# A change to a kernel

A Trainium2 kernel in Tile for eight cores. Each change is traced through the code before it is run; then its result is given, and at the end why.

## The inputs

From the reference program:

~~~python
D_MODEL = 2048
BATCH = 1
SEQ = 1024
DEPTH = 1
CHUNK = 64
MIX_WIDTH = D_MODEL
ATT_WIDTH = MIX_WIDTH // 2
HG_WIDTH = MIX_WIDTH - ATT_WIDTH
ATT_HEAD_DIM = 128
ATT_HEADS = ATT_WIDTH // ATT_HEAD_DIM
ATT_LEFT_CHUNKS = 8
ATT_BAND = ATT_LEFT_CHUNKS + 1
MAX_REL = 128
HG_EXPAND = 128
HG_HEADS = HG_WIDTH // HG_EXPAND
HG_KDIM = HG_EXPAND
HG_FDIM = HG_HEADS * HG_KDIM
HG_VDIM = HG_WIDTH // HG_HEADS
IN_SPLITS = (ATT_WIDTH, ATT_WIDTH, ATT_WIDTH, ATT_WIDTH, HG_FDIM, HG_FDIM, HG_WIDTH, HG_WIDTH)
IN_COLS = sum(IN_SPLITS)
EPS = 1e-6
kernel_name = "hymba_chunkattn_hgrn2_adaln_block"
_drawn_inputs = setup_float32
def setup_float32(seed: int = 0) -> dict:
    key = jax.random.key(0)
    ks = jax.random.split(key, 16)
    D = D_MODEL
    f32 = jnp.float32
    nrm = lambda k, s: jax.random.normal(k, s, f32)
    return {
        "x": nrm(ks[0], (BATCH, SEQ, D)),
        "c": nrm(ks[1], (BATCH, D)),
        "norm_g": 1.0 + 0.1 * nrm(ks[2], (DEPTH, D)),
        "w_ada": nrm(ks[3], (DEPTH, D, 3 * D)) * D ** -0.5,
        "b_ada": 0.01 * nrm(ks[4], (DEPTH, 3 * D)),
        "w_in": nrm(ks[5], (DEPTH, D, IN_COLS)) * D ** -0.5,
        "q_norm_g": 1.0 + 0.1 * nrm(ks[6], (DEPTH, ATT_HEAD_DIM)),
        "k_norm_g": 1.0 + 0.1 * nrm(ks[7], (DEPTH, ATT_HEAD_DIM)),
        "rel_bias": 0.5 * nrm(ks[8], (DEPTH, ATT_HEADS, 2 * MAX_REL + 1)),
        "lower_bounds": nrm(ks[9], (DEPTH + 1, HG_FDIM)),
        "hg_norm_g": 1.0 + 0.1 * nrm(ks[10], (DEPTH, HG_VDIM)),
        "w_out": nrm(ks[11], (DEPTH, MIX_WIDTH, D)) * MIX_WIDTH ** -0.5,
    }
def setup_float32(seed=0):
    import zlib
    import numpy as np
    out = dict(_drawn_inputs(seed))
    spreads = {}
    factors = {'b_ada': 5.985, 'q_norm_g': 8.0, 'k_norm_g': 8.0, 'rel_bias': 3.522, 'lower_bounds': 2.916}
    for name, (base, spread) in spreads.items():
        noise = np.random.default_rng([zlib.crc32(name.encode()), seed]).standard_normal(out[name].shape)
        drawn = base * np.exp(spread * noise) if base else spread * noise
        out[name] = __import__('jax').numpy.asarray(drawn.astype(out[name].dtype))
    for name, factor in factors.items():
        out[name] = (out[name] * factor).astype(out[name].dtype)
    return out
def setup_inputs():
    return {k: jnp.asarray(v).astype(jnp.bfloat16) for k, v in setup_float32(0).items()}
~~~

## The kernel

This version passes the check below. Parts that the changes do not touch are left out, as marked.

~~~python
import numpy as np
from concourse import bass, mybir
from concourse.libnrt import PhysicalAddress, get_dma_mask_from_physical, logical_to_physical_core_id
AF = mybir.ActivationFunctionType
ALU = mybir.AluOpType
BF = mybir.dt.bfloat16
F32 = mybir.dt.float32
U8 = mybir.dt.uint8
# ... lines 9 to 20 stand in the diff
    for l in range(5):
        h = 1 << l
        t = np.array([c for c in range(128) if (c // h) % 2 == 1])[None, :]
        ok = (s // (2 * h) == t // (2 * h)) & ((s // h) % 2 == 0)
        m[:, l] = np.tile(ok.astype(np.uint8), (1, 4))
    return m.reshape(128, 5 * 256)
def kernel(tc, ins, outs):
    import ml_dtypes
    nc = tc.nc
    out = outs[0]
    x = ins["x"][0]
    w_in = ins["w_in"][0]
    w_ada = ins["w_ada"][0]
    w_out = ins["w_out"][0]
    groups = [list(range(8))]
    SYNC = mybir.DependencyInfo(mybir.DependencyClass.Sync, mybir.DependencyReason.DATA)
    mask_dram = nc.inline_tensor(_level_masks(), name="lvl_masks")
    ident_dram = nc.inline_tensor(np.eye(128).astype(ml_dtypes.bfloat16), name="ident_c")
    fscr = nc.dram_tensor("bias_scr", [768], BF, kind="Internal")
    ET = mybir.EngineType
    def dep(inst, on, kind=SYNC):
        tc.add_manual_dep(inst.ins, on.ins.name, kind, reason="load behind this instruction")
    def store(cc, sem, dst, src, t0, n):
        flat = dst[:].rearrange("p r n c -> p r (n c)")
        for arm in tc.SwitchCoreId([ET.Pool, ET.SP], n=256):
# ... lines 46 to 49 left out
            masks = [get_dma_mask_from_physical(p, phys[0]) for p in phys]
            if rank:
                cc.remote_dma(flat[:, rank], src[:].rearrange("p n c -> p (n c)"), remote_sem=sem, pid=to.pnc, routing_id=to.rid, dma_engine_mask=masks[rank])
            else:
                cc.wait_entry_barrier(synchronizes=[flat])
                cc.wait_inc(sem, sum(m.bit_count() for m in masks[1:]), acquire=[flat])
                view = out[0].rearrange("(t p) (r c) -> p r t c", p=128, r=8)[:, :, t0:t0 + n, :]
                nc.sync.dma_start(out=view[:, 0], in_=src[:])
                for u in range(n):
                    nc.sync.dma_start(out=view[:, 1:8, u], in_=dst[:, 1:8, u])
# ... lines 60 to 238 stand in the diff
            nc.vector.tensor_scalar(lbt[:, 1:2], lbt[:, 0:1], -0.25, 0.25, op0=ALU.mult, op1=ALU.add)
            nc.vector.tensor_scalar(lbt[:, 2:3], lbt[:, 0:1], 0.25, 0.75, op0=ALU.mult, op1=ALU.add)
# ... lines 241 to 281 stand in the diff
                for c in range(4):
                    nc.tensor.matmul(G[:, c, :], lhsT=d["kb"][:, c * 128:(c + 1) * 128], rhs=d["qb"][:, c * 128:(c + 1) * 128], start=True, stop=True)
                nc.vector.tensor_tensor(d["At"][:], G[:], ident[:].unsqueeze(1).to_broadcast([128, 4, 128]), op=ALU.mult)
            def level(s, l):
                d = H[s]
                q, P, kk, At, Sf = d["q"], d["P"], d["kk"], d["At"], d["Sf"]
                h = 1 << l
                m = HT // (2 * h)
                X = wp.tile([128, HT], BF, name="X", bufs=3)
                nc.gpsimd.tensor_tensor(g4(X, h)[:, :, 0, :], g4(kk, h)[:, :, 0, :], g4(Sf, h)[:, :, 0, :], op=ALU.mult)
                nc.vector.tensor_tensor(g4(X, h)[:, :, 1, :], g4(q, h)[:, :, 1, :], g4(P, h)[:, :, 1, :], op=ALU.mult)
                nc.gpsimd.tensor_tensor(g4(Sf, h)[:, :, 0, :], g4(Sf, h)[:, :, 0, :], g4(P, h)[:, :, 1, h - 1:h].to_broadcast([128, m, h]), op=ALU.mult)
                nc.vector.tensor_tensor(g4(P, h)[:, :, 1, :], g4(P, h)[:, :, 1, :], g4(P, h)[:, :, 0, h - 1:h].to_broadcast([128, m, h]), op=ALU.mult)
                G = pw([128, 4, 64])
                for c in range(4):
                    cs = slice(c * 64 // h, (c + 1) * 64 // h)
                    nc.tensor.matmul(G[:, c, :], lhsT=X[:, c * 128:(c + 1) * 128], rhs=g4(X, h)[:, cs, 1, :], start=True, stop=True)
# ... lines 299 to 307 left out
            def finish(s):
# ... lines 309 to 312 left out
                pool_last.append(nc.gpsimd.tensor_tensor(kS[:], d["kk"][:], d["Sf"][:], op=ALU.mult))
# ... lines 314 to 318 left out
            vi = bp.tile([128, 8, 2, 128], BF, name="vi")
            def state(s):
# ... lines 321 to 324 left out
                S = wp.tile([128, 4, 128], F32, name="S", tag="Sf")
                d["S"], d["Sb"] = S, wp.tile([128, 4, 128], BF, name="Sb")
# ... lines 327 to 331 left out
                        nc.vector.scalar_tensor_tensor(S[:, c, :], prev, d["P"][:, c * 128 + 127:c * 128 + 128], pd[:, c, :], op0=ALU.mult, op1=ALU.add)
# ... lines 333 to 338 left out
            norm_last = []
            def rstd(sq):
# ... lines 341 to 343 left out
                nc.scalar.activation(r[:], p[:], AF.Ln, bias=epst[:], scale=1.0 / 128)
                norm_last.append(nc.scalar.activation(r[:], r[:], AF.Exp, scale=-0.5))
                return r
            def hg_out(s):
                d = H[s]
                po = pw([128, 4, 128])
                for c in range(4):
                    inter = d["Sb"][:, c - 1, :] if c else (H[0]["Sb"][:, 3, :] if s else None)
                    nc.tensor.matmul(po[:, c, :], lhsT=vi[:, 4 * s + c, 1, :], rhs=d["At"][:, c, :], start=True, stop=inter is None)
                    if inter is not None:
                        nc.tensor.matmul(po[:, c, :], lhsT=inter, rhs=d["qP"][:, c * 128:(c + 1) * 128], start=False, stop=True)
                d["po"] = po[:].rearrange("p c t -> p (c t)")
                d["sq"] = sumsq(d["po"])
            def hg_norm(s):
                d = H[s]
                r = rstd(d["sq"])
                d["on"] = on = wp.tile([128, HT], F32, name="on")
                nc.vector.scalar_tensor_tensor(on[:], d["po"], ogf[:], r[:], op0=ALU.mult, op1=ALU.mult)
# ... lines 362 to 368 stand in the diff
                j0 = max(0, i_ - 4)
                nk = i_ + 1 - j0
                W = nk * 128
                d["j0"], d["nk"] = j0, nk
                sc = psc.tile([128, 1024], F32, name="sc")
                lq = qT[:, s, c * 128:(c + 1) * 128]
                nc.tensor.matmul(sc[:, 0:min(W, 512)], lhsT=lq, rhs=kTf[:, j0 * 128:j0 * 128 + min(W, 512)], start=True, stop=True)
                if W > 512:
                    nc.tensor.matmul(sc[:, 512:W], lhsT=lq, rhs=kTf[:, j0 * 128 + 512:j0 * 128 + W], start=True, stop=True)
                sb = wp.tile([128, 640], F32, name="sb")
                mx = wp.tile([128, 1], F32, name="mx")
                nc.vector.tensor_tensor_reduce(out=sb[:, 0:W], in0=sc[:, 0:W], in1=bias[:, 640 - W:640], scale=1.0, scalar=-3.0e38, op0=ALU.add, op1=ALU.max, accum_out=mx[:])
                nc.vector.tensor_scalar(mx[:], mx[:], -1.0, None, op0=ALU.mult)
                d["Pm"] = Pm = wp.tile([128, 640], BF, name="Pm", tag="Pm", bufs=3)
                sm = wp.tile([128, 1], F32, name="sm")
                nc.scalar.activation(Pm[:, 0:W], sb[:, 0:W], AF.Exp, bias=mx[:], accum_out=sm[:])
                nc.vector.reciprocal(sm[:], sm[:])
                nc.vector.tensor_scalar(Pm[:, 0:W], Pm[:, 0:W], sm[:], None, op0=ALU.mult)
            def probsT(i_):
                d = A[i_]
                nk = d["nk"]
                pt = pw([128, 5, 128], BF)
                for j in range(nk):
                    nc.tensor.transpose(pt[:, j, :], d["Pm"][:, j * 128:(j + 1) * 128], ident[:])
                d["PT"] = PT = wp.tile([128, 5, 128], BF, name="PT")
                if i_ % 2:
                    nc.vector.tensor_copy(PT[:, 0:nk, :], pt[:, 0:nk, :])
                else:
# ... lines 397 to 402 stand in the diff
                nc.scalar.copy(att[s][:, c, :], pa[:])
            plan = []
            def pump():
                for f in (plan.pop(0) if plan else ()):
                    f()
            def proj(j, s):
                p = pj([128, HT])
                for k in range(16):
                    nc.tensor.matmul(p[:], lhsT=w_sb[:, TS[j], k, :], rhs=rhs(k, s), start=(k == 0), stop=(k == 15))
# ... lines 412 to 428 stand in the diff
            def qk_norm(j, s):
                p, sq = qk[j, s]
                r = rstd(sq)
# ... lines 432 to 444 stand in the diff
            def use_gate():
                pg = pw([128, 256])
                for i in range(2):
                    nc.tensor.matmul(pg[:], lhsT=ones[:], rhs=gd[:, i, :, :].rearrange("p i c -> p (i c)"), start=(i == 0), stop=(i == 1))
                gate = cp.tile([128, 256], F32, name="gate")
# ... lines 450 to 487 stand in the diff
        og = [op.tile([128, 8, n, 256], BF, name=f"og{g}") for g, (t0, n) in enumerate(OUT_GROUPS)]
        with tc.collective(replica_groups=groups, shared_outs=[t[:] for t in og], sems=len(og)) as cc:
            osend = [bp.tile([128, n, 256], BF, name=f"osend{g}") for g, (t0, n) in enumerate(OUT_GROUPS)]
            pos = [None] * len(og)
            def part(g, src, kb_):
                tile0, n = OUT_GROUPS[g]
                if kb_:
                    pos[g] = pj([128, n, 256])
                for u in range(n):
                    s, t0 = (tile0 + u) // 4, (tile0 + u) % 4 * 128
                    for r in range(8):
                        nc.tensor.matmul(pos[g][:, u, :], lhsT=src[s][:, r, t0:t0 + 128], rhs=wo[:, kb_ + r, :], start=(kb_ == 8 and u == 0 and r == 0), stop=(kb_ == 0 and u == n - 1 and r == 7))
            def emit(g):
                t0, n = OUT_GROUPS[g]
                nc.vector.tensor_tensor(osend[g][:], pos[g][:], xr[:, t0:t0 + n, :], op=ALU.add)
                store(cc, cc.sems[g], og[g], osend[g], t0, n)
            for kind, g in (("h", 0), ("a", 0), ("h", 1), ("a", 1), ("h", 2), ("a", 2), ("h", 3), ("a", 3), ("h", 4), ("a", 4)):
                if kind == "h":
                    part(g, mixh, 8)
                else:
# ... lines 508 to 514 stand in the diff
~~~

## The check

Each version is built for the chip and then run in the instruction-level simulator with its race detector on. The run must end, and the outputs must be finite and agree with the reference within bounds. A version can fail by a data race, a semaphore race, a deadlock, NaN or inf, wrong values, a read of memory that it has not written, or a refusal by the build. The simulator fills memory that was never written with NaN and refuses most reads of bytes that still belong to an earlier tile. Tile gives a tile its slot at its first write; tiles of one tag take their slots in the order in which the code first writes them, while other ready work may be reordered; a deadlock over slots is found when the kernel is built.

## Change 1, to the kernel above

~~~diff
--- before.py
+++ after.py
@@ -9,12 +9,13 @@
 ALLC = ("core_a", "core_b", "hbm")
 EPS = 1e-6
 NEG = -1.0e30
-PIECES = (1, 1, 2, 4, 4, 4)
+PIECES = (1, 1, 2, 2, 2, 2, 2, 2, 2)
+KS = 10
 HT = 512
-WARM = 7
+WARM = 2
 OUT_GROUPS = ((0, 2), (2, 2), (4, 2), (6, 1), (7, 1))
 def input_shard_spec():
-    return {"rel_bias": (None, ALLC, None), "lower_bounds": (None, ALLC)}
+    return {"rel_bias": (None, ALLC, None), "lower_bounds": (None, ALLC), "w_ada": (None, ALLC, None), "c": (None, ALLC)}
 def _level_masks():
     m = np.zeros((128, 5, 2 * HT // 4), np.uint8)
     s = np.arange(128)[:, None]
@@ -60,179 +61,278 @@
     with (
         tc.sbuf_pool(name="const", bufs=1) as cp,
         tc.sbuf_pool(name="big", bufs=1) as bp,
-        tc.psum_pool(name="pj", bufs=3) as pjp,
+        tc.psum_pool(name="pj", bufs=3, reuse_waits="tile") as pjp,
+        tc.psum_pool(name="pw", bufs=3, reuse_waits="tile") as pwp,
+        tc.psum_pool(name="psc", bufs=1, reuse_waits="tile") as psc,
     ):
         def pj(shape, dt=F32):
             return pjp.tile(shape, dt, name="pj", tag="pj")
+        def pw(shape, dt=F32):
+            return pwp.tile(shape, dt, name="pw", tag="pw")
         hpool = tc.sbuf_pool(name="hpool", bufs=1, side="right")
         hp = hpool.__enter__()
         spool = tc.sbuf_pool(name="start", bufs=1)
         sp = spool.__enter__()
-        spsum = tc.psum_pool(name="pstart", bufs=1)
-        spp = spsum.__enter__()
         pid = nc.sync.partition_id()
-        modg = bp.tile([128, 8, 4], F32, name="modg")
-        hs = [sp.tile([128, n, 128], BF, name=f"hs{i}") for i, n in enumerate(PIECES)]
+        pidv = nc.vector.partition_id()
+        modg = [bp.tile([128, 8, 16], F32, name=f"modg{j}") for j in range(3)]
         hg = [hp.tile([128, 8, n, 128], BF, name=f"hg{i}") for i, n in enumerate(PIECES)]
         mixh = [bp.tile([128, 8, HT], BF, name=f"mixh{s}") for s in range(2)]
         mixa = [bp.tile([128, 8, HT], BF, name=f"mixa{s}") for s in range(2)]
         NP = len(PIECES)
         x_sb = sp.tile([128, 2048], BF, name="x_sb")
-        prm = cp.tile([24, 128], BF, name="prm")
+        xn = sp.tile([128, 16, 128], BF, name="xn")
+        prm = cp.tile([66, 128], BF, name="prm")
         prm2 = cp.tile([5, 128], BF, name="prm2")
         ident = cp.tile([128, 128], BF, name="ident")
         rb = cp.tile([1, 257], BF, name="rb")
-        wss = sp.tile([128, 16, 2, 256], BF, name="wss")
+        wm = [sp.tile([128, 2, 2048], BF, name=f"wm{j}") for j in range(2)]
+        ws = sp.tile([128, 3, KS, 128], BF, name="ws")
         w_sb = bp.tile([128, 6, 16, 128], BF, name="w_sb")
         w_vi = bp.tile([128, 16, 2, 128], BF, name="w_vi")
         masks = cp.tile([128, 5, 256], U8, name="masks")
-        wg = bp.tile([128, 16, 256], BF, name="wg")
+        wg = bp.tile([128, 2, 2048], BF, name="wg")
         wo = bp.tile([128, 16, 256], BF, name="wo")
         xr = bp.tile([128, 8, 256], BF, name="xr")
-        wav = w_ada.rearrange("(k p) (j r c) -> p k j r c", p=128, j=3, r=8)
+        wav = w_ada.rearrange("(k p) (j c) -> p k j c", p=128, j=3)
         wiv = w_in.rearrange("(k p) (j r s) -> p k j r s", p=128, j=8, r=8)
-        TS = {4: 0, 5: 1, 0: 2, 1: 3, 3: 4, 7: 5}
+        TS = {5: 0, 4: 1, 1: 2, 0: 3, 3: 4, 7: 5}
+        PA = (5, 4, 1)
         KT = [(hg[i], u) for i, n in enumerate(PIECES) for u in range(n)]
         def load_w(j, k0, k1):
             ks = slice(k0, k1)
             dst = w_vi[:, ks, 0 if j == 2 else 1, :] if j in (2, 6) else w_sb[:, TS[j], ks, :]
             return nc.sync.dma_start(out=dst, in_=wiv[:, ks, j, bass.ds(pid, 1), :].rearrange("p k r s -> p k (r s)"))
+        def rhs(k, s):
+            t, u = KT[k]
+            return t[:, 4 * s:4 * s + 4, u, :]
+        def lhs(k, r):
+            t, u = KT[k]
+            return t[:, r, u, :]
         with tc.collective(
             replica_groups=groups,
-            shared_outs=[t[:] for t in (modg, *hg, *mixh, *mixa)],
-            sems=1 + NP + 4,
+            shared_outs=[t[:] for t in (*modg, *hg, *mixh, *mixa)],
+            sems=3 + NP + 4,
         ) as cc:
             sems = list(cc.sems)
-            def gather(dst, src, pat):
+            def gather(dst, src, pat, on=None):
                 sem = sems.pop()
                 inc = cc.remote_dma_broadcast_einops(dst, src, remote_sem=sem, repeat=pat)
                 trig = cc.last_trigger
+                if on is not None:
+                    dep(trig, on)
                 cc.wait_inc(sem, inc, acquire=[dst])
                 return trig
-            with tc.manual_schedule(engines={ET.PE, ET.DVE, ET.Activation, ET.SP, ET.Pool}):
-                nc.scalar.preload_act_table_set("exp_and_others")
-                nc.sync.dma_start(out=x_sb[:], in_=x[bass.ds(pid * 128, 128), :])
-                nc.scalar.dma_start(out=ident[:], in_=ident_dram[:, :])
-                nc.scalar.dma_start(out=prm[0:16, :], in_=ins["c"].rearrange("o (a p) -> (o a) p", p=128))
-                for k0, k1 in ((0, 8), (8, 12), (12, 16)):
-                    for j in range(2):
-                        nc.sync.dma_start(out=wss[:, k0:k1, j, :],
-                                          in_=wav[:, k0:k1, j, bass.ds(pid, 1), :].rearrange("p k r c -> p k (r c)"))
-                    if k0 == 0:
-                        nc.sync.dma_start(out=prm[16:22, :], in_=ins["b_ada"].rearrange("o (j r s p) -> o j r s p", j=3, r=8, s=2)[:, :, bass.ds(pid, 1), :, :].rearrange("o j r s p -> j (o r s) p"))
-                        nc.sync.dma_start(out=prm[22:24, :], in_=ins["norm_g"].rearrange("o (r s p) -> o r s p", r=8, s=2)[:, bass.ds(pid, 1), :, :].rearrange("o r s p -> (o r s) p"))
-                for k0, j in ((0, 4), (0, 5), (4, 4), (4, 5), (8, 4)):
-                    load_w(j, k0, k0 + 4)
-                ones = cp.tile([128, 128], BF, name="ones")
-                nc.vector.memset(ones[:], 1.0)
-                epst = cp.tile([128, 1], F32, name="epst")
-                nc.vector.memset(epst[:], EPS)
-                mhalf = cp.tile([128, 1], F32, name="mhalf")
-                nc.vector.memset(mhalf[:], -0.5)
-                misc = spp.tile([128, 512], F32, name="misc")
-                xt = [spp.tile([128, 4, 128], F32, name=f"xt{i}") for i in range(4)]
-                thc = cp.tile([128, 16], F32, name="thc")
-                xsq = sp.tile([128, 2, 1024], BF, name="xsq")
-                ssx = cp.tile([128, 2], F32, name="ssx")
-                nc.scalar.activation(xsq[:, 0, :], x_sb[:, 0:1024], AF.Square, accum_out=ssx[:, 0:1])
-                nc.vector.tensor_tensor_reduce(out=xsq[:, 1, :], in0=x_sb[:, 1024:2048], in1=x_sb[:, 1024:2048], scale=1.0, scalar=0.0, op0=ALU.mult, op1=ALU.add, accum_out=ssx[:, 1:2])
-                rsx = cp.tile([128, 1], F32, name="rsx")
-                nc.vector.tensor_tensor(rsx[:], ssx[:, 0:1], ssx[:, 1:2], op=ALU.add)
-                nc.vector.tensor_scalar(rsx[:], rsx[:], 1.0 / 2048, EPS, op0=ALU.mult, op1=ALU.add)
-                nc.gpsimd.tensor_tensor(rsx[:], rsx[:], mhalf[:], op=ALU.pow)
-                dhi = cp.tile([128, 128], BF, name="dhi")
-                dlo = cp.tile([128, 128], BF, name="dlo")
-                nc.vector.tensor_scalar(dhi[:], ident[:], rsx[:], None, op0=ALU.mult)
-                nc.vector.scalar_tensor_tensor(dlo[:], ident[:], rsx[:], dhi[:], op0=ALU.mult, op1=ALU.subtract)
-                for a in range(16):
+            start = tc.manual_schedule(engines={ET.PE, ET.DVE, ET.Activation, ET.SP, ET.Pool})
+            start.__enter__()
+            nc.scalar.preload_act_table_set("exp_and_others")
+            nc.scalar.dma_start(out=wm[1][:, :, 0:512], in_=wav[:, :, 1, 0:512])
+            nc.scalar.dma_start(out=ident[:], in_=ident_dram[:, :])
+            nc.scalar.dma_start(out=prm[0:2, :], in_=ins["c"].rearrange("o (a p) -> (o a) p", p=128))
+            nc.scalar.dma_start(out=prm[2:50, :], in_=ins["b_ada"].rearrange("o (a p) -> (o a) p", p=128))
+            nc.scalar.dma_start(out=prm[50:66, :], in_=ins["norm_g"].rearrange("o (a p) -> (o a) p", p=128))
+            for i in range(2):
+                nc.sync.dma_start(out=x_sb[:, i * 1024:(i + 1) * 1024], in_=x[bass.ds(pid * 128, 128), i * 1024:(i + 1) * 1024])
+            nc.sync.dma_start(out=wm[1][:, :, 512:1024], in_=wav[:, :, 1, 512:1024])
+            nc.sync.dma_start(out=wm[1][:, :, 1024:2048], in_=wav[:, :, 1, 1024:2048])
+            for j in PA:
+                load_w(j, 0, 2)
+            ones = cp.tile([128, 128], BF, name="ones")
+            nc.vector.memset(ones[:], 1.0)
+            epst = cp.tile([128, 1], F32, name="epst")
+            nc.vector.memset(epst[:], EPS)
+            onef = cp.tile([128, 1], F32, name="onef")
+            nc.vector.memset(onef[:], 1.0)
+            mhalf = cp.tile([128, 1], F32, name="mhalf")
+            nc.vector.memset(mhalf[:], -0.5)
+            xt = [pw([128, 4, 128]) for _ in range(3)]
+            sct = psc.tile([128, 1024], F32, name="sc")
+            xt.append(sct[:, 0:512].rearrange("p (a t) -> p a t", a=4))
+            misc = sct[:, 512:1024]
+            pprm = misc[:, 256:320].bitcast(BF)
+            nc.tensor.transpose(pprm[:, 0:66], prm[0:66, :], ident[0:66, 0:66])
+            prT = cp.tile([128, 66], F32, name="prT")
+            nc.vector.tensor_copy(prT[:], pprm[:, 0:66])
+            thc = cp.tile([128, 2], F32, name="thc")
+            nc.scalar.activation(thc[:], prT[:, 0:2], AF.Tanh, scale=0.5)
+            cact = cp.tile([128, 2], BF, name="cact")
+            nc.vector.scalar_tensor_tensor(cact[:], thc[:], 1.0, prT[:, 0:2], op0=ALU.add, op1=ALU.mult)
+            b8 = cp.tile([128, 48], F32, name="b8")
+            nc.vector.tensor_scalar(b8[:], prT[:, 2:50], 0.125, None, op0=ALU.mult)
+            nc.vector.tensor_scalar(b8[:, 16:32], b8[:, 16:32], 0.125, None, op0=ALU.add)
+            def mod_gemv(w, pm, f0, f1):
+                for f in range(f0, f1):
+                    for k in range(2):
+                        nc.tensor.matmul(pm[:, f:f + 1], lhsT=w[:, k, f * 128:(f + 1) * 128], rhs=cact[:, k:k + 1], start=(f == 0 and k == 0), stop=(f == 15 and k == 1))
+            def mod_send(pm, j):
+                m = cp.tile([128, 16], F32, name=f"msend{j}")
+                return m, nc.vector.scalar_tensor_tensor(m[:], pm, 0.5, b8[:, 16 * j:16 * j + 16], op0=ALU.mult, op1=ALU.add)
+            def mod_sum(j):
+                m = cp.tile([128, 16], F32, name=f"mod{j}")
+                nc.vector.tensor_reduce(out=m[:], in_=modg[j][:].rearrange("p r f -> p f r"), axis=mybir.AxisListType.X, op=ALU.add)
+                return m
+            xsq = sp.tile([128, 2048], BF, name="xsq")
+            ssx = cp.tile([128, 3], F32, name="ssx")
+            nc.scalar.activation(xsq[:, 0:1024], x_sb[:, 0:1024], AF.Square, scale=float(2048 ** -0.5), accum_out=ssx[:, 0:1])
+            nc.vector.tensor_tensor_reduce(out=xsq[:, 1024:1536], in0=x_sb[:, 1024:1536], in1=x_sb[:, 1024:1536], scale=1.0 / 2048, scalar=EPS, op0=ALU.mult, op1=ALU.add, accum_out=ssx[:, 1:2])
+            nc.scalar.activation(xsq[:, 1536:2048], x_sb[:, 1536:2048], AF.Square, scale=float(2048 ** -0.5), accum_out=ssx[:, 2:3])
+            rsx = cp.tile([128, 1], F32, name="rsx")
+            nc.vector.scalar_tensor_tensor(rsx[:], ssx[:, 0:1], ssx[:, 1:2], ssx[:, 2:3], op0=ALU.add, op1=ALU.add)
+            nc.gpsimd.tensor_tensor(rsx[:], rsx[:], mhalf[:], op=ALU.pow)
+            dhi = cp.tile([128, 128], BF, name="dhi")
+            dlo = cp.tile([128, 128], BF, name="dlo")
+            nc.vector.tensor_scalar(dhi[:], ident[:], rsx[:], None, op0=ALU.mult)
+            nc.vector.scalar_tensor_tensor(dlo[:], ident[:], rsx[:], dhi[:], op0=ALU.mult, op1=ALU.subtract)
+            def turn(a0, a1):
+                for a in range(a0, a1):
                     for i, d in enumerate((dhi, dlo)):
                         nc.tensor.matmul(xt[a % 2 + a // 8 * 2][:, a // 2 % 4, :], lhsT=x_sb[:, a * 128:(a + 1) * 128], rhs=d[:], start=(i == 0), stop=(i == 1))
-                pprm = misc[:, 256:288].bitcast(BF)
-                nc.tensor.transpose(pprm[:, 0:24], prm[0:24, :], ident[0:24, 0:24])
-                prT = cp.tile([128, 24], F32, name="prT")
-                nc.vector.tensor_copy(prT[:], pprm[:, 0:24])
-                nc.scalar.activation(thc[:], prT[:, 0:16], AF.Tanh, scale=0.5)
-                cact = cp.tile([128, 16], BF, name="cact")
-                nc.vector.scalar_tensor_tensor(cact[:], thc[:], 1.0, prT[:, 0:16], op0=ALU.add, op1=ALU.mult)
-                pm = misc[:, 0:4]
-                for k in range(16):
-                    for i in range(4):
-                        nc.tensor.matmul(pm[:, i:i + 1], lhsT=wss[:, k, i // 2, (i % 2) * 128:(i % 2) * 128 + 128], rhs=cact[:, k:k + 1], start=(k == 0 and i == 0), stop=(k == 15 and i == 3))
-                msend = cp.tile([128, 4], F32, name="msend")
-                nc.vector.scalar_tensor_tensor(msend[:], pm, 0.5, prT[:, 16:20], op0=ALU.mult, op1=ALU.add)
-                msend_i = nc.vector.scalar_tensor_tensor(msend[:, 2:4], msend[:, 2:4], 1.0, prT[:, 22:24], op0=ALU.add, op1=ALU.mult)
-                gather(modg[:], msend[:], "R p f -> S p R f")
-                dep(load_w(5, 8, 12), msend_i)
-                for i in range(WARM):
-                    nc.tensor.matmul(misc[:], lhsT=x_sb[:, 0:128], rhs=x_sb[:, 0:512], start=True, stop=True)
-                trig = []
-                a = 0
-                for i, n in enumerate(PIECES):
-                    for u in range(n):
-                        sc_, sh_ = modg[:, a // 2, 2 + a % 2:3 + a % 2], modg[:, a // 2, a % 2:a % 2 + 1]
-                        src = xt[a % 2 + a // 8 * 2][:, a // 2 % 4, :]
-                        if a % 2 == 0:
-                            nc.vector.tensor_scalar(hs[i][:, u, :], src, sc_, sh_, op0=ALU.mult, op1=ALU.add)
-                        else:
-                            nc.scalar.activation(hs[i][:, u, :], src, AF.Identity, bias=sh_, scale=sc_)
-                        a += 1
-                    trig.append(gather(hg[i][:], hs[i][:], "R p a t -> S p R a t"))
-                for j in (4, 5):
-                    dep(load_w(j, 12, 16), trig[0])
-                dep(nc.sync.dma_start(out=prm2[3:5, :], in_=ins["lower_bounds"][:, :]), trig[1])
-                nc.sync.dma_start(out=prm2[0:1, :], in_=ins["q_norm_g"][:, :])
-                nc.sync.dma_start(out=prm2[1:2, :], in_=ins["k_norm_g"][:, :])
-                nc.sync.dma_start(out=prm2[2:3, :], in_=ins["hg_norm_g"][:, :])
-                dep(nc.sync.dma_start(out=rb[:], in_=ins["rel_bias"].rearrange("o h n -> (o h) n")), trig[1])
-                for k0 in (0, 8):
-                    for j in (2, 6):
-                        dep(load_w(j, k0, k0 + 8), trig[2])
-                dep(nc.sync.dma_start(out=masks[:], in_=mask_dram[:, :].rearrange("p (l f) -> p l f", l=5)), trig[-1])
-                for j in (1, 0):
-                    for k0 in (0, 8):
-                        load_w(j, k0, k0 + 8)
-                for j in (7, 3):
-                    for k0 in (0, 8):
-                        load_w(j, k0, k0 + 8)
-                nc.sync.dma_start(out=wg[:], in_=wav[:, :, 2, bass.ds(pid, 1), :].rearrange("p k r c -> p k (r c)"))
-                nc.sync.dma_start(out=wo[:], in_=w_out.rearrange("(k p) (r c) -> p k r c", p=128, r=8)[:, :, bass.ds(pid, 1), :].rearrange("p k r c -> p k (r c)"))
-                nc.sync.dma_start(out=xr[:], in_=x.rearrange("(tb p) (r c) -> p tb r c", p=128, r=8)[:, :, bass.ds(pid, 1), :].rearrange("p tb r c -> p tb (r c)"))
-            spsum.__exit__(None, None, None)
-            spool.__exit__(None, None, None)
-            wpool = tc.sbuf_pool(name="work", bufs=2, reuse_waits="tile")
-            wp = wpool.__enter__()
-            wpsum = tc.psum_pool(name="pw", bufs=3, reuse_waits="tile")
-            pwp = wpsum.__enter__()
-            spsum2 = tc.psum_pool(name="psc", bufs=1, reuse_waits="tile")
-            psc = spsum2.__enter__()
-            def pw(shape, dt=F32):
-                return pwp.tile(shape, dt, name="pw", tag="pw")
-            def rhs(k, s):
-                t, u = KT[k]
-                return t[:, 4 * s:4 * s + 4, u, :]
-            def lhs(k, r):
-                t, u = KT[k]
-                return t[:, r, u, :]
-            def g4(t, h):
-                return t[:].rearrange("p (m w h) -> p m w h", w=2, h=h)
-            order = tc.manual_schedule(engines={ET.PE})
-            order.__enter__()
+            def evac(a, n=1):
+                src = xt[a % 2 + a // 8 * 2][:, a // 2 % 4:a // 2 % 4 + n, :]
+                dst = xn[:, a:a + 2 * n - 1:2, :]
+                if a % 2 == 0:
+                    nc.vector.tensor_copy(dst, src)
+                else:
+                    nc.scalar.copy(dst, src)
+            pm1 = misc[:, 0:16]
+            mod_gemv(wm[1], pm1, 0, 4)
+            turn(0, 4)
+            mod_gemv(wm[1], pm1, 4, 16)
+            turn(4, 16)
+            evac(0)
+            evac(1)
+            evac(2)
+            evac(3)
+            piece0 = [sum(PIECES[:i]) for i in range(NP + 1)]
+            def send_x(i, on=None):
+                return gather(hg[i][:], xn[:, piece0[i]:piece0[i + 1], :], "R p a t -> S p R a t", on)
+            send_x(0)
+            msend, msend_i = mod_send(pm1, 1)
+            gather(modg[1][:], msend[:], "R p f -> S p R f")
+            send_x(1)
+            send_x(2)
+            for a, n in ((4, 2), (5, 2), (8, 2), (9, 2), (12, 2), (13, 2)):
+                evac(a, n)
+            for i, (k0, k1) in enumerate(((2, 4), (4, 6))):
+                for j in PA:
+                    ld = load_w(j, k0, k1)
+                    if i == 0 and j == PA[0]:
+                        dep(ld, msend_i)
+            for i in range(WARM):
+                nc.tensor.matmul(misc[:], lhsT=x_sb[:, 0:128], rhs=x_sb[:, 0:512], start=True, stop=True)
+            sc_ = mod_sum(1)
+            nc.vector.tensor_tensor(sc_[:], sc_[:], prT[:, 50:66], op=ALU.mult)
+            def scale_w(k0, k1):
+                for k in range(k0, k1):
+                    nc.vector.tensor_scalar(ws[:, :, k, :], w_sb[:, 0:3, k, :], sc_[:, k:k + 1], None, op0=ALU.mult)
+            scale_w(0, 6)
             pf = [pj([128, HT]) for _ in range(2)]
             pq = [pj([128, HT]), pw([128, HT])]
-            for k in range(16):
-                if k == 14:
-                    pp2 = pw([128, 8], BF)
+            pk = [pw([128, HT]) for _ in range(2)]
+            PAD = ((5, pf), (4, pq), (1, pk))
+            bcol = cp.tile([128, 3], F32, name="bcol")
+            bhalf = cp.tile([128, 2], F32, name="bhalf")
+            def modulate(k):
+                t, u = KT[k]
+                v = t[:, :, u, :]
+                if k % 2 == 0:
+                    nc.vector.tensor_scalar(v, v, sc_[:, k:k + 1], sh_[:, k:k + 1], op0=ALU.mult, op1=ALU.add)
+                else:
+                    nc.scalar.activation(v, v, AF.Identity, bias=sh_[:, k:k + 1], scale=sc_[:, k:k + 1])
+            def mm_k(i, k):
+                j, dst = PAD[i]
+                w = ws[:, i, k, :] if k < KS else w_sb[:, i, k, :]
+                return [nc.tensor.matmul(dst[s][:], lhsT=w, rhs=rhs(k, s), start=(k == 0), stop=(k == 15)) for s in range(2)]
+            def after(insts, on):
+                dep(insts[0], on)
+            LATE = 14
+            for k in range(LATE):
+                M = mm_k(0, k)[0]
+                for i in (1, 2):
+                    mm_k(i, k)
+                if k == 0:
+                    send_x(3, M)
+                    after([load_w(j, 6, 8) for j in PA], M)
+                    scale_w(6, 8)
+                if k == 1:
+                    send_x(4, M)
+                    dep(nc.sync.dma_start(out=wm[0][:, :, 0:1024], in_=wav[:, :, 0, 0:1024]), M)
+                    nc.sync.dma_start(out=wm[0][:, :, 1024:2048], in_=wav[:, :, 0, 1024:2048])
+                if k == 2:
+                    after([load_w(j, 8, 10) for j in PA], M)
+                    scale_w(8, KS)
+                if k == 3:
+                    send_x(5, M)
+                    after([load_w(j, 10, 12) for j in PA], M)
+                if k == 5:
+                    send_x(6, M)
+                    after([load_w(j, 12, 14) for j in PA], M)
+                if k == 6:
+                    pm0 = misc[:, 16:32]
+                    mod_gemv(wm[0], pm0, 0, 16)
+                    msend0, _ = mod_send(pm0, 0)
+                    gather(modg[0][:], msend0[:], "R p f -> S p R f")
+                if k == 7:
+                    send_x(7, M)
+                    after([load_w(j, 14, 16) for j in PA], M)
+                    dep(nc.sync.dma_start(out=prm2[3:5, :], in_=ins["lower_bounds"][:, :]), M)
+                    nc.sync.dma_start(out=prm2[0:1, :], in_=ins["q_norm_g"][:, :])
+                    nc.sync.dma_start(out=prm2[1:2, :], in_=ins["k_norm_g"][:, :])
+                    nc.sync.dma_start(out=prm2[2:3, :], in_=ins["hg_norm_g"][:, :])
+                    nc.sync.dma_start(out=rb[:], in_=ins["rel_bias"].rearrange("o h n -> (o h) n"))
+                if k == KS - 1:
+                    last_x = send_x(8, M)
+                    for k0 in (0, 8):
+                        for j in (2, 6):
+                            ld = load_w(j, k0, k0 + 8)
+                            if k0 == 0 and j == 2:
+                                dep(ld, M)
+                    frow = cp.tile([1, 768], BF, name="frow")
+                    nc.gpsimd.tensor_copy(frow[:, 0:256], rb[:, 1:257])
+                    nc.gpsimd.tensor_copy(frow[:, 256:768], rb[:, 256:257].to_broadcast([1, 512]))
+                    nc.sync.dma_start(out=fscr[:].unsqueeze(0), in_=frow[:])
+                    brev = sp.tile([128, 640], BF, name="brev")
+                    nc.sync.dma_start(out=brev[:], in_=bass.AP(fscr, 0, [[1, 128], [1, 640]]))
+                    bias = cp.tile([128, 640], BF, name="bias")
+                    nc.gpsimd.tensor_copy(bias[:], brev[:, ::-1])
+                    nc.gpsimd.memset(bias[64:128, 0:64], NEG)
+                    nc.gpsimd.memset(bias[0:64, 576:640], NEG)
+                    sh_ = mod_sum(0)
+                    shb = cp.tile([128, 16], BF, name="shb")
+                    nc.vector.tensor_copy(shb[:], sh_[:])
+                    for a in range(KS, 12):
+                        modulate(a)
+                    for a in range(KS):
+                        modulate(a)
+                if k == KS:
+                    for i in range(3):
+                        for a in range(KS):
+                            nc.tensor.matmul(misc[:, 32 + i:33 + i], lhsT=w_sb[:, i, a, :], rhs=shb[:, a:a + 1], start=(i == 0 and a == 0), stop=(i == 2 and a == KS - 1))
+                    nc.vector.tensor_copy(bcol[:], misc[:, 32:35])
+                    nc.vector.tensor_scalar(bhalf[:], bcol[:, 0:2], 0.5, None, op0=ALU.mult)
+                if k in (11, 13):
+                    for a in (k + 1, k + 2):
+                        modulate(a)
+                if k == 11:
+                    pp2 = misc[:, 384:392].bitcast(BF)
                     nc.tensor.transpose(pp2[:, 0:5], prm2[0:5, :], ident[0:5, 0:5])
-                for j, dst in ((5, pf), (4, pq)):
-                    for s in range(2):
-                        nc.tensor.matmul(dst[s][:], lhsT=w_sb[:, TS[j], k, :], rhs=rhs(k, s), start=(k == 0), stop=(k == 15))
+            dep(nc.sync.dma_start(out=masks[:], in_=mask_dram[:, :].rearrange("p (l f) -> p l f", l=5)), M)
+            for j in (0, 7, 3):
+                for k0 in (0, 8):
+                    load_w(j, k0, k0 + 8)
+            nc.sync.dma_start(out=wg[:], in_=wav[:, :, 2, :])
+            nc.sync.dma_start(out=wo[:], in_=w_out.rearrange("(k p) (r c) -> p k r c", p=128, r=8)[:, :, bass.ds(pid, 1), :].rearrange("p k r c -> p k (r c)"))
+            nc.sync.dma_start(out=xr[:], in_=x.rearrange("(tb p) (r c) -> p tb r c", p=128, r=8)[:, :, bass.ds(pid, 1), :].rearrange("p tb r c -> p tb (r c)"))
+            for i in range(3):
+                for k in range(LATE, 16):
+                    mm_k(i, k)
             prT2 = cp.tile([128, 5], F32, name="prT2")
             nc.vector.tensor_copy(prT2[:], pp2[:, 0:5])
             qgf = cp.tile([128, 1], F32, name="qgf")
             nc.vector.tensor_scalar(qgf[:], prT2[:, 0:1], float(128 ** -0.5), None, op0=ALU.mult)
             kgf = prT2[:, 1:2]
             ogf = cp.tile([128, 1], F32, name="ogf")
-            nc.vector.tensor_scalar(ogf[:], prT2[:, 2:3], 0.5, None, op0=ALU.mult)
+            nc.vector.tensor_copy(ogf[:], prT2[:, 2:3])
             lbt = cp.tile([128, 4], F32, name="lbt")
             nc.vector.tensor_tensor(lbt[:, 0:1], prT2[:, 3:4], prT2[:, 4:5], op=ALU.subtract)
             nc.scalar.activation(lbt[:, 0:1], lbt[:, 0:1], AF.Tanh, scale=0.5)
@@ -241,41 +341,40 @@
             nc.vector.tensor_scalar(lbt[:, 3:4], lbt[:, 1:2], 0.5, None, op0=ALU.mult)
             lbn = cp.tile([128, 1], F32, name="lbn")
             nc.vector.tensor_scalar(lbn[:], lbt[:, 1:2], -0.5, None, op0=ALU.mult)
+            start.__exit__(None, None, None)
+            order = tc.manual_schedule(engines={ET.PE})
+            order.__enter__()
+            spool.__exit__(None, None, None)
+            wpool = tc.sbuf_pool(name="work", bufs=2, reuse_waits="tile")
+            wp = wpool.__enter__()
+            def g4(t, h):
+                return t[:].rearrange("p (m w h) -> p m w h", w=2, h=h)
             H = []
             for s in range(2):
                 t2 = wp.tile([128, HT], F32, name="t2", tag="t2")
-                nc.scalar.activation(t2[:], pf[s][:], AF.Tanh, scale=0.5)
+                nc.scalar.activation(t2[:], pf[s][:], AF.Tanh, bias=bhalf[:, 0:1], scale=0.5)
                 P = wp.tile([128, HT], F32, name="P")
                 nc.vector.tensor_scalar(P[:], t2[:], lbt[:, 1:2], lbt[:, 2:3], op0=ALU.mult, op1=ALU.add)
                 kk = wp.tile([128, HT], F32, name="kk")
                 nc.vector.tensor_scalar(kk[:], t2[:], lbn[:], lbt[:, 3:4], op0=ALU.mult, op1=ALU.add)
-                t1 = wp.tile([128, HT], F32, name="t1", tag="t1")
-                nc.scalar.activation(t1[:], pq[s][:], AF.Tanh, scale=0.5)
-                q = wp.tile([128, HT], F32, name="q")
-                nc.vector.scalar_tensor_tensor(q[:], t1[:], 1.0, pq[s][:], op0=ALU.add, op1=ALU.mult)
-                qb = wp.tile([128, HT], BF, name="qb")
                 kb = wp.tile([128, HT], BF, name="kb")
                 nc.scalar.copy(kb[:], kk[:])
+                Sf = wp.tile([128, HT], F32, name="Sf", tag="Sf")
+                nc.gpsimd.memset(Sf[:], 1.0)
+                H.append(dict(P=P, kk=kk, kb=kb, Sf=Sf))
+            for s in range(2):
+                t1 = wp.tile([128, HT], F32, name="t1", tag="t1")
+                gate_last = nc.scalar.activation(t1[:], pq[s][:], AF.Tanh, bias=bhalf[:, 1:2], scale=0.5)
+                q = wp.tile([128, HT], F32, name="q")
+                nc.vector.tensor_scalar(q[:], pq[s][:], bcol[:, 1:2], None, op0=ALU.add)
+                nc.vector.scalar_tensor_tensor(q[:], t1[:], 1.0, q[:], op0=ALU.add, op1=ALU.mult)
+                qb = wp.tile([128, HT], BF, name="qb")
                 nc.scalar.copy(qb[:], q[:])
-                At = wp.tile([128, 4, 128], BF, name="At")
-                Sf = wp.tile([128, HT], F32, name="Sf", tag="Sf")
-                with tc.issue_after(trig[-1].ins):
-                    nc.gpsimd.memset(Sf[:], 1.0)
-                H.append(dict(q=q, P=P, kk=kk, qb=qb, kb=kb, At=At, Sf=Sf))
-            frow = cp.tile([1, 768], BF, name="frow")
-            with tc.issue_after(trig[-1].ins):
-                nc.gpsimd.tensor_copy(frow[:, 0:256], rb[:, 1:257])
-                nc.gpsimd.tensor_copy(frow[:, 256:768], rb[:, 256:257].to_broadcast([1, 512]))
-            nc.sync.dma_start(out=fscr[:].unsqueeze(0), in_=frow[:])
-            brev = wp.tile([128, 640], BF, name="brev", tag="Pm", bufs=3)
-            nc.sync.dma_start(out=brev[:], in_=bass.AP(fscr, 0, [[1, 128], [1, 640]]))
-            bias = cp.tile([128, 640], BF, name="bias")
+                H[s].update(q=q, qb=qb, At=wp.tile([128, 4, 128], BF, name="At"))
+            kraw = [wp.tile([128, HT], F32, name="kraw", tag="att") for s in range(2)]
+            for s in range(2):
+                nc.scalar.activation(kraw[s][:], pk[s][:], AF.Identity, bias=bcol[:, 2:3])
             pool_last = []
-            def bias_prep():
-                with tc.issue_after(pool_last[-1].ins):
-                    nc.gpsimd.tensor_copy(bias[:], brev[:, ::-1])
-                    nc.gpsimd.memset(bias[64:128, 0:64], NEG)
-                    nc.gpsimd.memset(bias[0:64, 576:640], NEG)
             def diag(s):
                 d = H[s]
                 G = pw([128, 4, 128])
@@ -362,7 +461,7 @@
             kT = bp.tile([128, 2, HT], BF, name="kT")
             qT = bp.tile([128, 2, HT], BF, name="qT")
             kTf = kT[:].rearrange("p s t -> p (s t)")
-            att = [wp.tile([128, 4, 128], F32, name="att") for _ in range(2)]
+            att = []
             A = [dict() for _ in range(8)]
             def scores(i_):
                 d, (s, c) = A[i_], divmod(i_, 4)
@@ -397,6 +496,8 @@
                     nc.scalar.copy(PT[:, 0:nk, :], pt[:, 0:nk, :])
             def values(i_):
                 d, (s, c) = A[i_], divmod(i_, 4)
+                if c == 0:
+                    att.append(wp.tile([128, 4, 128], F32, name="att", tag="att"))
                 pa = pw([128, 128])
                 for j in range(d["nk"]):
                     nc.tensor.matmul(pa[:], lhsT=vi[:, d["j0"] + j, 0, :], rhs=d["PT"][:, j, :], start=(j == 0), stop=(j == d["nk"] - 1))
@@ -412,17 +513,9 @@
                     if k % 4 == 3:
                         pump()
                 return p
-            from functools import partial as F
-            lv = [[F(level, s, l) for s in range(2)] for l in range(7)]
-            plan = [[], [], [F(diag, 0), F(diag, 1)], lv[0], lv[1], lv[2], lv[3], lv[4]]
-            for tp in range(4):
-                p = pj([128, 2, 256])
-                for u in range(2):
-                    for k in range(16):
-                        nc.tensor.matmul(p[:, u, :], lhsT=lhs(k, 2 * tp + u), rhs=w_vi[:, k, :, :].rearrange("p j c -> p (j c)"), start=(k == 0), stop=(k == 15))
-                    if u == 1:
-                        nc.scalar.copy(vi[:, 2 * tp:2 * tp + 2, :, :].rearrange("p u j c -> p u (j c)"), p[:])
-                    pump()
+            def preload_ln():
+                with tc.issue_after(gate_last.ins):
+                    nc.scalar.preload_act_table_set("natural_log_exp_and_others")
             qk = {}
             def qk_sq(j, s, p):
                 qk[j, s] = (p, sumsq(p[:]))
@@ -432,13 +525,15 @@
                 dst, g = (kT, kgf) if j == 1 else (qT, qgf[:])
                 nc.vector.scalar_tensor_tensor(dst[:, s, :], p[:], g, r[:], op0=ALU.mult, op1=ALU.mult)
             gd = wp.tile([128, 2, 2, 128], BF, name="gd", bufs=1)
+            def send_gate():
+                pg = pw([128, 16])
+                mod_gemv(wg, pg, 0, 16)
+                msend2, _ = mod_send(pg[:], 2)
+                gather(modg[2][:], msend2[:], "R p f -> S p R f")
             def make_gate():
-                pg = pw([128, 512])
-                for i in range(2):
-                    for k in range(16):
-                        nc.tensor.matmul(pg[:, 256 + i:257 + i], lhsT=wg[:, k, i * 128:(i + 1) * 128], rhs=cact[:, k:k + 1], start=(k == 0), stop=(k == 15))
+                gsum = mod_sum(2)
                 gcol = cp.tile([128, 2], F32, name="gcol")
-                nc.vector.scalar_tensor_tensor(gcol[:], pg[:, 256:258], 0.5, prT[:, 20:22], op0=ALU.mult, op1=ALU.add)
+                nc.vector.tensor_copy(gcol[:], gsum[:, bass.ds(pidv * 2, 2)])
                 for i in range(2):
                     nc.vector.tensor_scalar(gd[:, 0, i, :], ident[:], gcol[:, i:i + 1], None, op0=ALU.mult)
                     nc.vector.scalar_tensor_tensor(gd[:, 1, i, :], ident[:], gcol[:, i:i + 1], gd[:, 0, i, :], op0=ALU.mult, op1=ALU.subtract)
@@ -450,38 +545,52 @@
                 nc.scalar.copy(gate[:], pg[:])
                 for k in range(0, 16, 4):
                     nc.gpsimd.tensor_tensor(wo[:, k:k + 4, :], wo[:, k:k + 4, :], gate[:].unsqueeze(1).to_broadcast([128, 4, 256]), op=ALU.mult)
-            def preload_ln():
-                tc.keep_in_program_order(nc.scalar.preload_act_table_set("natural_log_exp_and_others"))
-            plan = [
-                [F(lv[5][0])], [F(lv[5][1])], [F(lv[6][0])], [F(lv[6][1])],
-                [F(finish, 0), preload_ln], [F(finish, 1), F(qk_norm, 1, 0)], [bias_prep], [F(state, 0)],
-                [F(state, 1)], [F(qk_norm, 0, 0), F(hg_out, 0)], [make_gate], [F(hg_norm, 0), F(hg_out, 1)],
-                [F(scores, 0), use_gate], [F(hg_norm, 1), F(qk_norm, 1, 1)], [F(scores, 1)], [F(probsT, 0)],
-                [F(scores, 2), F(values, 0)], [F(qk_norm, 0, 1), F(probsT, 1)], [F(scores, 3), F(values, 1)], [F(probsT, 2)],
-                [F(scores, 4), F(values, 2)], [F(probsT, 3)], [F(scores, 5), F(values, 3)], [F(probsT, 4)],
-                [F(scores, 6), F(values, 4)], [F(probsT, 5)], [F(scores, 7), F(values, 5)], [F(probsT, 6)],
-                [F(values, 6)], [F(probsT, 7)], [F(values, 7)], [],
-            ]
-            for s in range(2):
-                for j in (1, 0):
-                    qk_sq(j, s, proj(j, s))
+            from functools import partial as F
+            lv = [[F(level, s, l) for s in range(2)] for l in range(7)]
+            plan = [[preload_ln, F(qk_sq, 1, 0, kraw[0]), F(qk_sq, 1, 1, kraw[1])], [F(diag, 0), F(diag, 1)], lv[0], [F(qk_norm, 1, 0)] + lv[1], [F(qk_norm, 1, 1)] + lv[2], lv[3], lv[4], []]
+            for tp in range(4):
+                p = pj([128, 2, 256])
+                for u in range(2):
+                    for k in range(16):
+                        nc.tensor.matmul(p[:, u, :], lhsT=lhs(k, 2 * tp + u), rhs=w_vi[:, k, :, :].rearrange("p j c -> p (j c)"), start=(k == 0), stop=(k == 15))
+                    if u == 1:
+                        nc.scalar.copy(vi[:, 2 * tp:2 * tp + 2, :, :].rearrange("p u j c -> p u (j c)"), p[:])
+                    pump()
             def zgate(j, s):
                 p = proj(j, s)
                 t1 = wp.tile([128, HT], F32, name="t1", tag="t1")
-                with tc.issue_after(norm_last[-1].ins):
-                    nc.scalar.activation(t1[:], p[:], AF.Tanh, scale=0.5)
+                nc.scalar.activation(t1[:], p[:], AF.Exp, scale=-1.0)
+                nc.gpsimd.tensor_scalar(t1[:], t1[:], 1.0e30, None, op0=ALU.min)
+                nc.scalar.activation(t1[:], t1[:], AF.Ln, bias=onef[:])
+                nc.scalar.activation(t1[:], t1[:], AF.Exp, scale=-1.0)
                 z = wp.tile([128, HT], F32, name="t2", tag="t2")
-                nc.vector.scalar_tensor_tensor(z[:], t1[:], 1.0, p[:], op0=ALU.add, op1=ALU.mult)
+                nc.vector.tensor_tensor(z[:], t1[:], p[:], op=ALU.mult)
                 return z
+            def mix_h(s):
+                m = wp.tile([128, HT], BF, name="mh", tag="m")
+                nc.vector.tensor_tensor(m[:], H[s]["on"][:], Z[7, s][:], op=ALU.mult)
+                gather(mixh[s][:], m[:], "R p t -> S p R t")
+            def mix_a(s):
+                m = wp.tile([128, HT], BF, name="ma", tag="m")
+                nc.vector.tensor_tensor(m[:], att[s][:].rearrange("p c t -> p (c t)"), Z[3, s][:], op=ALU.mult)
+                gather(mixa[s][:], m[:], "R p t -> S p R t")
+            Z = {}
+            plan = [
+                [F(lv[5][0])], [F(lv[5][1])], [F(lv[6][0])], [F(lv[6][1])],
+                [F(finish, 0)], [F(finish, 1), F(qk_norm, 0, 0)], [F(state, 0), send_gate], [F(state, 1), F(scores, 0)],
+                [F(hg_out, 0)], [F(probsT, 0), F(scores, 1)], [F(hg_norm, 0), F(values, 0), make_gate], [F(hg_out, 1), F(probsT, 1)],
+                [F(scores, 2), F(values, 1), use_gate], [F(hg_norm, 1), F(qk_norm, 0, 1)], [F(probsT, 2), F(scores, 3)], [F(values, 2)],
+                [F(probsT, 3), F(scores, 4)], [F(values, 3)], [F(mix_a, 0), F(probsT, 4), F(scores, 5)], [F(values, 4)],
+                [F(probsT, 5), F(scores, 6)], [F(values, 5)], [F(probsT, 6), F(scores, 7)], [F(values, 6), F(probsT, 7)],
+            ]
             for s in range(2):
-                z = zgate(7, s)
-                m = wp.tile([128, HT], BF, name="mh", tag="m")
-                nc.vector.tensor_tensor(m[:], H[s]["on"][:], z[:], op=ALU.mult)
-                gather(mixh[s][:], m[:], "R p t -> S p R t")
-                z = zgate(3, s)
-                m = wp.tile([128, HT], BF, name="ma", tag="m")
-                nc.vector.scalar_tensor_tensor(m[:], att[s][:].rearrange("p c t -> p (c t)"), 0.5, z[:], op0=ALU.mult, op1=ALU.mult)
-                gather(mixa[s][:], m[:], "R p t -> S p R t")
+                qk_sq(0, s, proj(0, s))
+            for s in range(2):
+                Z[7, s] = zgate(7, s)
+                mix_h(s)
+                Z[3, s] = zgate(3, s)
+            values(7)
+            mix_a(1)
         hpool.__exit__(None, None, None)
         opool = tc.sbuf_pool(name="opool", bufs=1, side="right")
         op = opool.__enter__()
@@ -508,7 +617,5 @@
                     part(g, mixa, 0)
                     emit(g)
             order.__exit__(None, None, None)
-            spsum2.__exit__(None, None, None)
-            wpsum.__exit__(None, None, None)
         opool.__exit__(None, None, None)
         wpool.__exit__(None, None, None)
~~~

### Trace

1. The hunks, in order.
- Constants: `PIECES` becomes nine pieces, plus `KS = 10`; `w_ada` and `c` are sharded over eight cores (256 rows each).
- Pools: `pj` 3, `pw` 3 and `psc` 1 (two banks) exist from the start; `pstart` goes. New tiles: `modg[0..2]`, `xn`, `wm`, `ws`; `prm` has 66 rows; 16 collective semaphores.
- Start: partial GEMV per core, broadcast, `mod_sum`; raw normalised x is sent; j=5,4,1 are projected with scaled weights `ws` for k<10 and in-place modulated `hg` for k>=10; `bcol` is the shift correction.
- Gates: biases in the tanh gates, `kraw` under tag `att`, `bias` built early, `ogf` loses 0.5.
- Attention: `att` tiles are made in `values`.
- Tail: gate through `modg[2]` and `pidv`; `zgate` by Exp, Ln, Exp; a 24-entry plan.
- Exits of the removed pools go.

2. Semaphores and shapes. `sems=3 + NP + 4` is 3+9+4 = 16. Gathers: `modg` 1, 0 and 2; nine `send_x`; four mix. That is 16 pops, each semaphore used once. `piece0` is 0,1,2,4,6,8,10,12,14,16, and source `xn[:, piece0[i]:piece0[i+1], :]` is [128,n,128] against `hg[i]` [128,8,n,128].

3. Modulation arithmetic. `pm` sums two k-tiles of the local 256 rows; `mod_send` gives 0.5*pm + b/8. Eight partials sum to the GEMV plus b. For j=1, `b8[:, 16:32]` gains 0.125, hence +1 in total, and `sc_` is then multiplied by `prT[:, 50:66]`, the 16 columns of `norm_g`. The rows of `prm` are 2+48+16 = 66; the transpose fills 66 of 128 bf16 slots of `misc[:, 256:320]`.

4. `misc` is the second bank of `sct`. Does a `start` there destroy a live group? Order on PE: `pprm`; `pm1`, with one start at f=0,k=0; `WARM`; `pm0` at k=6; the `bcol` columns at k=10; `pp2` at k=11. By the Trainium skill's PSUM page a first matmul clears the bits of its whole bank, not its data, and later columns with clear bits overwrite. The two halves of `pm1` are split only by `turn(0, 4)`, which writes `xt[0]` and `xt[1]` in other banks. No group is open when the next start comes. `WARM` overwrites `pm1`, but `mod_send(pm1, 1)` is an earlier tracked read.

5. PSUM slots at the start. `xt[0..2]` take the three `pw` slots, first written at a=0, 1 and 8. `pq[1]`, `pk[0]` and `pk[1]` then need all three. Every `evac` is emitted before and depends only on finished turns, so the slots come free. `pf` and `pq[0]` take the three `pj`. The banks total 3+3+2 = 8.

6. `evac` indices. a=0..3 write xn 0..3. (4,2) writes 4,6; (5,2) writes 5,7; (8,2) writes 8,10; (9,2) writes 9,11; (12,2) writes 12,14; (13,2) writes 13,15. All 16 are written. Send 0 needs xn 0, send 1 needs xn 1, and send 2 needs 2 and 3.

7. Can the chain of pieces close a cycle over cores? Sends 3,4,5,6,7,8 wait for M at k=0,1,3,5,7,9 and carry k = 4-5, 6-7, 8-9, 10-11, 12-13, 14-15. Each carried k is later than its trigger. The weight loads behind M0, M2, M3, M5 and M7 carry 6-7, 8-9, 10-11, 12-13 and 14-15, also later. DVE reaches `scale_w(6, 8)` after `scale_w(0, 6)`, which M0 needs. `wm[0]` is behind M1 and read at k=6. The SP store of `frow` waits for Pool, which waits for M9 and for `rb`, loaded at k=7. No cycle appears.

8. Are `hg` tiles modulated too early or left out? At k=9, after the three `mm_k(i, 9)`, tiles 10,11 and then 0..9 are modulated; at k=11, 12 and 13; at k=13, 14 and 15. Tiles 0..9 were read raw through `ws` first; each of 10..15 is modulated before its `mm_k`. The overwrite of 0..9 waits for the tracked matmul reads. `sh_` is assigned before the first `modulate`. The later `lhs` and `rhs` reads see all 16 modulated.

9. The correction. Raw tiles give W·sc·xn; `bcol` adds W·sh for a<10; tiles 10..15 carry their own shift. Columns i=0,1,2 are j=5,4,1. `bhalf[:, 0:1]` serves `pf`, `bhalf[:, 1:2]` and `bcol[:, 1:2]` serve `pq`, and `bcol[:, 2:3]` serves `kraw`. Tanh(0.5p+0.5b) is right, and q is 2·silu as before.

10. The scaling of the norm: Square with scale 2048^-0.5 sums x²/2048; the DVE part starts from EPS with 1/2048. One EPS in all, then pow -0.5. `zgate` now yields silu, not 2·silu: `ogf` lost 0.5 and `mix_a` lost its 0.5. The `min` at 1e30 precedes Ln, and inputs of order one keep Exp small.

11. Gate columns. `gsum[:, bass.ds(pidv * 2, 2)]` ranges to column 15; column f holds outputs f*128+p, so 2·pid and 2·pid+1 are this core's 256. `gcol` is written before `gd`. Partial sends at entry 6 precede `use_gate` at 12 on every core.

12. Plan by entry: proj(0,0) 0-3, (0,1) 4-7, (7,0) 8-11, (3,0) 12-15, (7,1) 16-19, (3,1) 20-23. `hg_norm` 0 at 10 precedes `mix_h(0)`; `hg_norm` 1 at 13 precedes `mix_h(1)`; `values(3)` at 17 and Z[3,0] precede `mix_a(0)` at 18. `scores(4)` at 16 follows `qk_norm(0, 1)` at 13. Both `kT` halves are normalised in the first plan, before `scores(0)`.

13. Slots in the tail. `po` of `hg_out(1)` (11) is live until 13, while `pt`, `pa` and the gate's `pg` pass through `pw`. Three slots suffice if a freed one may be taken in any order, and Tile allocates from a free pool. A strict rotation would put `pg` on the slot of `po` and block PE; the free pool does not. `sumsq` has a similar order, (0,1), hg0, hg1 freed as hg0, hg1, (0,1): two live at once. Its lines are left out, so its buffer count is unseen. `pj` holds (0,1) until entry 13, and the next tiles use the two others.

14. Tag `att`: kraw0, kraw1, att0, att1, in that order of first write. The `kraw` reads end in `qk_norm(1, s)` of the first plan, before `values(0)`. Tag `t2`: Z[7,0] is used by `mix_h(0)` before Z[7,1] is written.

15. Space. `modg` grows by 1408 bytes, and the small constants by roughly 0.8 KiB. The start pool grows but is replaced by the work pool. Hidden work tiles prevent an exact total; growth is about 2.2 KiB. Engines: `nc.gpsimd.tensor_scalar` on `t1` reads and writes SBUF, not PSUM.

16. Weighing. The riskiest new access is the in-place write of `hg`, closed by `modulate(a)` standing after `mm_k(i, 9)` and by tracked reads. Remaining doubts: the slot order of step 13, the space of step 15, and bf16 rounding of `xn` and `ws` under the sharp q/k gains. None is shown to fail, so a pass is forecast.

Verdict before the run: it passes the check (chance of passing: 70 in 100).

### Result

The version passed the check.

## Why change 1 passed

A near version read memory that it had not written, or went out of bounds:

~~~text
concourse.bass_interp.WorkerFailure: Worker process crashed during simulation: 1 (exit code 1), 2 (exit code 1), 3 (exit code 1), 4 (exit code 1), 5 (exit code 1), 6 (exit code 1), 7 (exit code 1)
Worker 1 raised RuntimeError: Attempt to read data for sbuf tensor w_sb_144 (id: 31) accessed memory that's uninitialized
(The other workers' errors are in this exception's `raised`, and on stderr.)
~~~

From that version to this one:

~~~diff
--- before.py
+++ after.py
@@ -223,6 +223,8 @@
             sc_ = mod_sum(1)
             nc.vector.tensor_tensor(sc_[:], sc_[:], prT[:, 50:66], op=ALU.mult)
-            for k in range(KS):
-                nc.vector.tensor_scalar(ws[:, :, k, :], w_sb[:, 0:3, k, :], sc_[:, k:k + 1], None, op0=ALU.mult)
+            def scale_w(k0, k1):
+                for k in range(k0, k1):
+                    nc.vector.tensor_scalar(ws[:, :, k, :], w_sb[:, 0:3, k, :], sc_[:, k:k + 1], None, op0=ALU.mult)
+            scale_w(0, 6)
             pf = [pj([128, HT]) for _ in range(2)]
             pq = [pj([128, HT]), pw([128, HT])]
@@ -252,4 +254,5 @@
                     send_x(3, M)
                     after([load_w(j, 6, 8) for j in PA], M)
+                    scale_w(6, 8)
                 if k == 1:
                     send_x(4, M)
@@ -258,4 +261,5 @@
                 if k == 2:
                     after([load_w(j, 8, 10) for j in PA], M)
+                    scale_w(8, KS)
                 if k == 3:
                     send_x(5, M)
~~~

The riskiest place is the read of `w_sb` by the weight scaling. `scale_w` reads `w_sb[:, 0:3, k, :]` on DVE, and the loads of those columns are spread through the `k` loop: `load_w(j, 0, 2)` and the pairs (2,4), (4,6) come before it, but `load_w(j, 6, 8)` is written only at `k == 0` and `load_w(j, 8, 10)` only at `k == 2`.

Tile derives a read-after-write dependency from the order in which the code issues instructions. A read written before its load has no earlier writer to wait for. That is what the near version did: `for k in range(KS)` with `KS = 10` scaled columns 6 to 9 ahead of the lines that load them. Its message names `w_sb_144` as uninitialized, which fits; that column 6 is the first such read is likely, since the message names no column.

Here `scale_w(0, 6)` covers only loaded columns, `scale_w(6, 8)` follows the load at `k == 0`, and `scale_w(8, KS)` follows the load at `k == 2`. Each also precedes the `mm_k` that reads `ws`: columns 6 and 7 are used at `k` = 6 and 7, columns 8 and 9 at `k` = 8 and 9.

On a chip. No chip run of this version is shown, and a pass in the simulator leaves that open.

The trace in hindsight. The forecast was right, resting on steps 7 and 8. The near version's risk was only half met: step 7 mentions `scale_w(6, 8)` for its DVE order and names the loads for 6-7 and 8-9, but no step matches each scaled column of `w_sb` with its load; step 16 ranks the `hg` overwrite as riskiest instead.

Step 7's "Each carried k is later than its trigger" holds: 4, 6, 8, 10, 12, 14 exceed 0, 1, 3, 5, 7, 9. The counts of 16 semaphores, 66 rows, eight banks and 1408 bytes recount correctly.

The pass settles the slot doubt of step 13, the space doubt of step 15 and the rounding doubt of step 16 for this checker. Step 13 rested on the left-out `sumsq` lines and on an assumption about the free pool.

To carry over. When weight loads are spread through a loop to overlap with compute, match every column that an instruction reads with a load written earlier in the code, because a read written ahead of its load gets no dependency on it.
